# A change to a kernel

A Trainium2 kernel in Tile for eight cores. Each change is traced through the code before it is run; then its result is given, and at the end why.

## The inputs

From the reference program:

~~~python
D_MODEL = 1024
BATCH = 1
SEQ = 512
DEPTH = 4
N_MIXERS = 3
GRID_W = 64
D_FF = -(-8 * D_MODEL // (3 * 256)) * 256
NORM_EPS = 1e-6
NEG_INF = -1e30
QBLK = 128
A_GROUPS = ((128, 1), (512, 4), (2048, 16))
A_NG = len(A_GROUPS)
A_HEAD_DIM = 64
A_HEADS = D_MODEL // A_HEAD_DIM
A_QKV = 3 * A_NG * A_HEADS * A_HEAD_DIM
B_HEAD_DIM = 128
B_HEADS = D_MODEL // B_HEAD_DIM
B_KV_HEADS = 2
B_ROPE_THETA = 10000.0
B_QKV = (B_HEADS + 2 * B_KV_HEADS) * B_HEAD_DIM
C_HEADS = 16
C_Q_LORA = 384
C_KV_LORA = 256
C_NOPE = 64
C_ROPE = 32
C_V = 64
C_ROPE_THETA = 10000.0
C_IN = C_Q_LORA + C_KV_LORA + C_ROPE
N_A = (DEPTH + 2) // 3
N_B = (DEPTH + 1) // 3
N_C = DEPTH // 3
kernel_name = 'hybrid_dilated_axial_mla_encoder'
_drawn_inputs = setup_float32
def setup_float32(seed: int = 0) -> dict:
    key = jax.random.key(0)
    ks = jax.random.split(key, 20)
    f32 = jnp.float32
    def w(k, shape, fan_in):
        return jax.random.normal(k, shape, f32) * (fan_in ** -0.5)
    def g(k, shape):
        return 1.0 + 0.05 * jax.random.normal(k, shape, f32)
    return {
        'x': jax.random.normal(ks[0], (BATCH, SEQ, D_MODEL), f32),
        'norm_mix_pre': g(ks[1], (DEPTH, D_MODEL)),
        'norm_mix_post': g(ks[2], (DEPTH, D_MODEL)),
        'norm_ffn_pre': g(ks[3], (DEPTH, D_MODEL)),
        'norm_ffn_post': g(ks[4], (DEPTH, D_MODEL)),
        'ffn_wg': w(ks[5], (DEPTH, D_MODEL, D_FF), D_MODEL),
        'ffn_wu': w(ks[6], (DEPTH, D_MODEL, D_FF), D_MODEL),
        'ffn_wd': w(ks[7], (DEPTH, D_FF, D_MODEL), D_FF),
        'a_wqkv': w(ks[8], (N_A, D_MODEL, A_QKV), D_MODEL),
        'a_wo': w(ks[9], (N_A, A_HEADS * A_HEAD_DIM, D_MODEL), A_HEADS * A_HEAD_DIM),
        'b_wqkv': w(ks[10], (N_B, D_MODEL, B_QKV), D_MODEL),
        'b_qnorm': g(ks[11], (N_B, B_HEAD_DIM)),
        'b_knorm': g(ks[12], (N_B, B_HEAD_DIM)),
        'b_wo': w(ks[13], (N_B, B_HEADS * B_HEAD_DIM, D_MODEL), B_HEADS * B_HEAD_DIM),
        'c_win': w(ks[14], (N_C, D_MODEL, C_IN), D_MODEL),
        'c_qnorm': g(ks[15], (N_C, C_Q_LORA)),
        'c_kvnorm': g(ks[16], (N_C, C_KV_LORA)),
        'c_wuq': w(ks[17], (N_C, C_Q_LORA, C_HEADS * (C_NOPE + C_ROPE)), C_Q_LORA),
        'c_wukv': w(ks[18], (N_C, C_KV_LORA, C_HEADS * (C_NOPE + C_V)), C_KV_LORA),
        'c_wo': w(ks[19], (N_C, C_HEADS * C_V, D_MODEL), C_HEADS * C_V),
    }
def setup_float32(seed=0):
    import zlib
    import numpy as np
    out = dict(_drawn_inputs(seed))
    spreads = {}
    factors = {'b_knorm': 2.848, 'c_qnorm': 8.0}
    for name, (base, spread) in spreads.items():
        noise = np.random.default_rng([zlib.crc32(name.encode()), seed]).standard_normal(out[name].shape)
        drawn = base * np.exp(spread * noise) if base else spread * noise
        out[name] = __import__('jax').numpy.asarray(drawn.astype(out[name].dtype))
    for name, factor in factors.items():
        out[name] = (out[name] * factor).astype(out[name].dtype)
    return out
def setup_inputs():
    return {k: jnp.asarray(v).astype(jnp.bfloat16) for k, v in setup_float32(0).items()}
~~~

## The kernel

This version passes the check below.

~~~python
import numpy as np
import ml_dtypes
import concourse.bass as bass
from concourse import mybir
BF = mybir.dt.bfloat16
H = mybir.dt.float16
F32 = mybir.dt.float32
I32 = mybir.dt.int32
ACT = mybir.ActivationFunctionType
ALU = mybir.AluOpType
AX = mybir.AxisListType
GROUPS = [list(range(8))]
EPS = 1e-6
DEPTH = 4
FF = 352
def input_shard_spec():
    ax = ("core_a", "core_b", "hbm")
    return {
        "x": (None, ax, None),
        "ffn_wg": (None, None, ax),
        "ffn_wu": (None, None, ax),
        "ffn_wd": (None, ax, None),
        "c_wuq": (None, None, ax),
        "c_wukv": (None, None, ax),
    }
def _bf(a):
    return np.ascontiguousarray(np.asarray(a, dtype=np.float32)).astype(ml_dtypes.bfloat16)
def _hf(a):
    return np.ascontiguousarray(np.asarray(a, dtype=np.float32)).astype(np.float16)
def _pos_tokens():
    p = np.arange(512)
    s, rr, R, i = p // 256, (p // 128) % 2, (p // 16) % 8, p % 16
    return 64 * R + 4 * i + 2 * s + rr
NEG = -60000.0
def _tables():
    pos = _pos_tokens()
    j = np.arange(128)
    dist = np.zeros((128, 2304), np.float32)
    ok = np.zeros((128, 2304), bool)
    for r in range(4):
        d = np.abs((r + 4 * j)[:, None] - pos[None, :])
        dist[:, r * 512:(r + 1) * 512] = d
        ok[:, r * 512:(r + 1) * 512] = d <= 64
    dj = np.abs(j[:, None] - j[None, :])
    dist[:, 2048:2176] = 4 * dj
    ok[:, 2048:2176] = dj <= 64
    dist[:, 2176:2304] = 4 * dj
    ok[:, 2176:2304] = dj % 4 == 0
    dist = np.where(ok, dist, 1e9)
    sl = (2.0 ** (-8.0 * np.arange(1, 49) / 48)).astype(np.float32).reshape(3, 16)
    slopes = np.zeros((8, 128, 6), np.float32)
    for c in range(8):
        for h in range(2):
            for g in range(3):
                slopes[c, :, h * 3 + g] = -sl[g, 2 * c + h]
    fr = 10000.0 ** (-np.arange(32) * 2.0 / 64)
    bc = np.zeros((512, 128), np.float32)
    bs = np.zeros((512, 128), np.float32)
    for a, pp in enumerate((pos // 64, pos % 64)):
        ang = pp[:, None] * fr[None, :]
        for pr in range(2):
            sli = slice(a * 64 + pr * 32, a * 64 + pr * 32 + 32)
            bc[:, sli] = np.cos(ang)
            bs[:, sli] = np.sin(ang) * (-1 if pr == 0 else 1)
    bc = bc.reshape(4, 128, 128).transpose(1, 0, 2)
    bs = bs.reshape(4, 128, 128).transpose(1, 0, 2)
    fc = 10000.0 ** (-np.arange(16) * 2.0 / 32)
    ang = pos[None, :] * np.concatenate([fc, fc])[:, None]
    sg = np.where(np.arange(32) < 16, -1.0, 1.0)[:, None]
    cq = np.concatenate([np.cos(ang), np.cos(ang), np.sin(ang) * sg, np.sin(ang) * sg], 0)
    ck = np.zeros((8, 64, 64), np.float32)
    for c in range(8):
        l = np.arange(64)
        p = (l // 32) * 256 + ((l // 16) % 2) * 128 + c * 16 + l % 16
        a = pos[p][None, :] * np.concatenate([fc, fc])[:, None]
        ck[c, 0:32] = np.cos(a)
        ck[c, 32:64] = np.sin(a) * sg
    return dict(dist=_bf(dist), slopes=slopes, bc=_hf(bc), bs=_hf(bs), cq=_hf(cq), ck=ck,
                ident=_bf(np.eye(128)), identh=_hf(np.eye(128)))
def kernel(tc, ins, outs):
    nc = tc.nc
    T = _tables()
    dr = {k: nc.inline_tensor(v, name="tab_" + k) for k, v in T.items()}
    pid = nc.sync.partition_id()
    with (
        tc.sbuf_pool(name="const", bufs=1) as cp,
        tc.sbuf_pool(name="wts", bufs=1) as wp,
        tc.sbuf_pool(name="work", bufs=2) as kp,
        tc.psum_pool(name="ps", bufs=2) as pp,
        tc.manual_schedule(engines={mybir.EngineType.PE, mybir.EngineType.Activation,
                                    mybir.EngineType.DVE, mybir.EngineType.SP}),
    ):
        V, S, PE = nc.vector, nc.scalar, nc.tensor
        def bank(name, shape=(128, 512), dt=F32, tag="t"):
            return pp.tile(list(shape), dt, name=name, tag=tag, bufs=2 if tag == "t" else 1)
        def bank2(name, shape=(128, 1024)):
            return pp.tile(list(shape), F32, name=name, tag="s", bufs=2)
        anchor = [None]
        def mm(*a, **k):
            anchor[0] = PE.matmul(*a, **k)
        queue, done, credit = [], set(), [0.0]
        clock, hold, events, tasks = [0.0], [0.0], {}, []
        def post(key, lat):
            events[key] = clock[0] + lat
        def spawn(gen, prio, lat=0.0):
            tasks.append([prio, clock[0] + lat, gen, None, False])
            tasks.sort(key=lambda x: x[0])
        def keep_warm(us):
            n = int(us * 0.95 / 0.135)
            if n > 0:
                ps = bank("warm", (128, 256))
                for _ in range(n):
                    PE.matmul(ps[:], ones[:], warm[:], start=True, stop=True)
        slack = [1.0, 0.0]
        def drive():
            while tasks:
                best, soon = None, None
                blocked = any(x[0] == 100 and x[4] for x in tasks)
                for x in tasks:
                    if x[3] is not None:
                        if x[3] not in events:
                            continue
                        x[1], x[3] = max(x[1], events[x[3]]), None
                    if x[1] <= clock[0]:
                        best = x
                        break
                    soon = x[1] if soon is None else min(soon, x[1])
                if best is None:
                    if blocked:
                        keep_warm(soon - clock[0])
                    clock[0] = soon
                    continue
                best[4] = False
                try:
                    y = next(best[2])
                except StopIteration:
                    tasks.remove(best)
                    continue
                if isinstance(y, str):
                    best[3], best[4] = y, True
                else:
                    clock[0] += y[0]
                    lat = y[1]
                    if best[0] < 100 and lat > 0 and not blocked:
                        lat = lat * slack[0] + slack[1]
                    best[1] = clock[0] + lat
                    if best[0] == 100:
                        feed(sum(y))
        def run(entry):
            for d in entry[2]():
                if anchor[0] is not None:
                    tc.add_manual_dep(
                        d.ins, anchor[0].ins.name,
                        mybir.DependencyInfo(mybir.DependencyClass.Sync, mybir.DependencyReason.DATA),
                        reason="pace the loads")
        def feed(us):
            credit[0] = min(credit[0] + us * 0.9, 1.5)
            if clock[0] < hold[0]:
                return
            while queue and credit[0] > 0 and (queue[0][1] is None or queue[0][1] in done):
                e = queue.pop(0)
                credit[0] -= e[3]
                run(e)
        def need(key):
            while any(e[0] == key for e in queue):
                run(queue.pop(0))
        def later(key, after, cost, fn):
            queue.append((key, after, fn, cost))
        W, made = {}, {}
        def wtile(key, shape, tag, bufs=1, dt=BF):
            if key not in W:
                W[key] = wp.tile(list(shape), dt, name=key, tag=tag, bufs=bufs)
            return W[key]
        def q_aqkv(l, after=None):
            src = ins["a_wqkv"][l].rearrange("(f p) (c n) -> p f c n", p=128, n=1024)
            for k in (0, 3, 1, 4, 2, 5, 6, 7, 8):
                def fn(k=k):
                    t = wtile(f"aw{l}", [128, 9, 8, 128], "aw")
                    return [nc.sync.dma_start(out=t[:, k], in_=src[:, :, k, bass.ds(pid * 128, 128)])]
                later(f"aqkv{l}", after, 1.5, fn)
        def q_wo(l, src, after=None):
            v = src.rearrange("(f p) n -> p f n", p=128)
            for k in range(8):
                def fn(k=k):
                    t = wtile(f"wo{l}", [128, 8, 1024], "wo", 2)
                    return [nc.sync.dma_start(out=t[:, k, :], in_=v[:, k, :])]
                later(f"wo{l}", after, 0.8, fn)
        def q_ffn(l, after=None):
            for k in ("wg", "wu"):
                v = ins["ffn_" + k][l].rearrange("(f p) n -> p f n", p=128)
                for hf in range(2):
                    def fn(k=k, hf=hf, v=v):
                        t = wtile(f"{k}{l}", [128, 8, FF], k, 2)
                        return [nc.sync.dma_start(out=t[:, 4 * hf:4 * hf + 4, :], in_=v[:, 4 * hf:4 * hf + 4, :])]
                    later(f"ffn{l}", after, 1.1, fn)
            for m in range(3):
                def fn(m=m):
                    M = 128 if m < 2 else 96
                    t = wtile(f"wd{l}", [128, 3, 1024], "wd", 2)
                    return [nc.sync.dma_start(out=t[0:M, m, :], in_=ins["ffn_wd"][l, m * 128:m * 128 + M])]
                later(f"ffn{l}", after, 0.8, fn)
        def q_const(key, shape, dt, srcs, cost=0.4, after=None):
            def fn():
                t = W[key] = cp.tile(list(shape), dt, name=key)
                return [nc.sync.dma_start(out=o(t), in_=i) for o, i in srcs]
            later(key, after, cost, fn)
        def full(t):
            return t[:]
        xin = kp.tile([64, 1024], BF, name="xin", tag="dsnd")
        nc.sync.dma_start(out=xin[:], in_=ins["x"][0])
        ident = cp.tile([128, 128], BF, name="ident")
        nc.scalar.dma_start(out=ident[:], in_=dr["ident"][:, :])
        S.preload_act_table_set("natural_log_exp_and_others")
        grows = cp.tile([128, 128], BF, name="grows")
        for gi, k in enumerate(("norm_mix_pre", "norm_mix_post", "norm_ffn_pre", "norm_ffn_post")):
            nc.sync.dma_start(out=grows[gi * 32:(gi + 1) * 32, :],
                              in_=ins[k][:, :].rearrange("l (f p) -> (l f) p", p=128))
        ones = cp.tile([128, 128], BF, name="ones")
        V.memset(ones[:], 1.0)
        warm = cp.tile([128, 256], BF, name="warm")
        V.memset(warm[:], 1.0)
        epst = cp.tile([128, 1], F32, name="epst")
        V.memset(epst[:], EPS)
        onet = cp.tile([128, 1], F32, name="onet")
        V.memset(onet[:], 1.0)
        csnd = [cp.tile([128, 2, 16, 6], H, name=f"csnd{s}") for s in range(2)]
        for s in range(2):
            V.memset(csnd[s][:], 0.0)
        q_aqkv(0)
        for _ in range(2):
            run(queue.pop(0))
        def load_dist():
            W["dist"] = kp.tile([128, 2304], BF, name="dist", tag="rc", bufs=1)
            return [nc.sync.dma_start(out=W["dist"][:], in_=dr["dist"][:, :])]
        later("dist", None, 1.8, load_dist)
        q_const("slopes", [128, 6], F32, [(full, dr["slopes"][bass.ds(pid, 1)].rearrange("a p c -> (a p) c"))])
        q_const("identh", [128, 128], H, [(full, dr["identh"][:, :])])
        q_wo(0, ins["a_wo"][0])
        q_ffn(0)
        bsrc = ins["b_wqkv"][0].rearrange("(f p) n -> p f n", p=128)
        kvo = nc.sync.snap((pid // 4) * 128)
        for c, off in enumerate((pid * 128, kvo + 1024, kvo + 1280)):
            def fn(c=c, off=off):
                t = wtile("bcw", [128, 8, 1088], "aw")
                return [nc.sync.dma_start(out=t[:, :, 704 + c * 128:704 + (c + 1) * 128], in_=bsrc[:, :, bass.ds(off, 128)])]
            later("wb", "a0", 1.5, fn)
        q_const("bct", [128, 4, 128], H, [(full, dr["bc"][:, :, :])])
        q_const("bst", [128, 4, 128], H, [(full, dr["bs"][:, :, :])])
        q_const("bgain", [128, 2, 128], BF, [
            (lambda t: t[:, 0, :], ins["b_qnorm"][0].partition_broadcast(128)),
            (lambda t: t[:, 1, :], ins["b_knorm"][0].partition_broadcast(128))])
        q_wo(1, ins["b_wo"][0])
        q_ffn(1)
        wsrc = ins["c_win"][0].rearrange("(f p) n -> p f n", p=128)
        for k in range(4):
            def fn(k=k):
                t = W["bcw"]
                return [nc.sync.dma_start(out=t[:, 2 * k:2 * k + 2, 0:672], in_=wsrc[:, 2 * k:2 * k + 2, :])]
            later("win", None, 1.1, fn)
        q_const("crows", [5, 128], BF, [
            (lambda t: t[0:3, :], ins["c_qnorm"][0].rearrange("(f p) -> f p", p=128)),
            (lambda t: t[3:5, :], ins["c_kvnorm"][0].rearrange("(f p) -> f p", p=128))])
        q_const("ckt", [64, 64], F32, [(full, dr["ck"][bass.ds(pid, 1)].rearrange("a p c -> (a p) c"))])
        q_const("wuq", [128, 3, 192], BF, [(full, ins["c_wuq"][0].rearrange("(f p) n -> p f n", p=128))], 0.6)
        q_const("wukv", [128, 2, 256], BF, [(full, ins["c_wukv"][0].rearrange("(f p) n -> p f n", p=128))], 0.5)
        q_const("cqt", [128, 512], H, [(full, dr["cq"][:, :])])
        q_wo(2, ins["c_wo"][0], "wo0")
        q_ffn(2, "ffn0")
        q_aqkv(1, "c")
        q_wo(3, ins["a_wo"][1], "wo1")
        q_ffn(3, "ffn1")
        h_res = cp.tile([128, 2, 8, 32], F32, name="h_res")
        def coll(out, in_, stream=None, **kw):
            with tc.collective(replica_groups=GROUPS, shared_outs=[out], sems=1, stream=stream) as cc:
                inc = cc.remote_dma_broadcast_einops(out, in_, remote_sem=cc.sems[0], **kw)
                cc.wait_inc(cc.sems[0], inc, acquire=[out])
        def rsqrt(out, ms, n):
            S.activation(out, ms, ACT.Ln, bias=epst[0:out.shape[0], :], scale=1.0 / n)
            S.activation(out, out, ACT.Exp, scale=-0.5)
        def gain(a, l):
            return gains[:, a, l, :].unsqueeze(2).to_broadcast([128, 8, 32])
        def square(src, name):
            sq = kp.tile([128, 8, 32], BF, name=name + "sq", tag="sq")
            S.activation(sq[:], src, ACT.Square)
            return sq
        def mean_r(sq, ms, name, beside=None):
            for f in range(8):
                mm(ms, ones[:], sq[:, f, :], start=(f == 0), stop=(f == 7))
            r = kp.tile([128, 32], F32, name=name + "r", tag="nr")
            S.activation(r[:], ms, ACT.Ln, bias=epst[:], scale=1.0 / 1024)
            if beside:
                beside()
            S.activation(r[:], r[:], ACT.Exp, scale=-0.5)
            yield 0.25, 0.4
            return r[:].unsqueeze(1).to_broadcast([128, 8, 32])
        def post_norm(ps, s, a, l, ms, name, out=None):
            sq = square(ps, name)
            yg = kp.tile([128, 8, 32], F32, name=name + "yg", tag="yg")
            yield 0.0, 0.45
            hold[0] = max(hold[0], clock[0] + 5.0)
            r = yield from mean_r(sq, ms, name, lambda: V.tensor_tensor(yg[:], ps, gain(a, l), ALU.mult))
            V.tensor_tensor(yg[:], yg[:], r, ALU.mult)
            V.tensor_tensor(h_res[:, s] if out is None else out, yg[:], h_res[:, s], ALU.add)
            yield 0.0, 0.7
        def pre_norm(s, a, l, out, ms, name):
            sq = square(h_res[:, s], name)
            hg = kp.tile([128, 8, 32], F32, name=name + "hg", tag="hg")
            V.tensor_tensor(hg[:], h_res[:, s], gain(a, l), ALU.mult)
            hold[0] = max(hold[0], clock[0] + 3.0)
            yield 0.0, 0.45
            r = yield from mean_r(sq, ms, name)
            return V.tensor_tensor(out, hg[:], r, ALU.mult)
        def send_y(s, a, l, yt, ms, name, key):
            snd = kp.tile([128, 2, 128], H, name=name + "snd", tag="snd")
            sent = yield from pre_norm(s, a, l, snd[:].rearrange("p a (i f) -> p f (a i)", f=8), ms, name)
            if key[0:2] == "y0":
                anchor[0] = sent
            coll(yt[:, 2 * s:2 * s + 2].rearrange("p a r i f -> p a r (i f)"), snd[:],
                 repeat="R p a c -> S p a R c", stream=f"s{s}")
            post(key, 2.9)
            hold[0] = max(hold[0], clock[0] + 1.5)
        def new_yt(name):
            return kp.tile([128, 4, 8, 16, 8], H, name=name, tag="yt")
        def setcols(yt, s, f):
            return yt[:, 2 * s:2 * s + 2, :, :, f].rearrange("p a r i -> p (a r i)")
        def clscols(yt, r, f):
            return yt[:, r, :, :, f].rearrange("p r i -> p (r i)")
        hps = bank("hps")
        for f in range(8):
            mm(hps[:, f * 64:(f + 1) * 64], xin[:, f * 128:(f + 1) * 128],
               ident[0:64, 0:64].rearrange("p (i r) -> p r i", r=4), start=True, stop=True)
        hv = hps[:].rearrange("p (f s i) -> p s f i", f=8, s=2)
        for s in range(2):
            V.tensor_copy(h_res[:, s], hv[:, s])
        gps = bank("gps", (128, 128), BF)
        PE.transpose(gps[:], grows[:], ident[:])
        gains = cp.tile([128, 4, 4, 8], F32, name="gains")
        V.tensor_copy(gains[:], gps[:].rearrange("p (a l f) -> p a l f", a=4, l=4))
        yt = new_yt("yt0")
        for s in range(2):
            spawn(send_y(s, 0, 0, yt, bank(f"m0s{s}", tag="oc"[s])[:, 0:32], f"m0s{s}", f"y0{s}"), s)
        keep_warm(1.0)
        drive()
        keep_warm(1.6)
        def prep_bias():
            need("identh")
            bias = cp.tile([128, 2, 4, 768], H, name="bias")
            dist, slopes = W["dist"], W["slopes"]
            for h in range(2):
                c = h * 3
                V.tensor_scalar(bias[:, h, :, 0:512], dist[:, 0:2048].rearrange("p (r k) -> p r k", r=4),
                                slopes[:, c:c + 1], NEG, op0=ALU.mult, op1=ALU.max)
                for g in (1, 2):
                    V.tensor_scalar(bias[:, h, :, 384 + g * 128:512 + g * 128],
                                    dist[:, 1920 + g * 128:2048 + g * 128].unsqueeze(1).to_broadcast([128, 4, 128]),
                                    slopes[:, c + g:c + g + 1], NEG, op0=ALU.mult, op1=ALU.max)
            return bias
        def expo(src, Wd, scale, mx, nm):
            P = kp.tile([128, Wd], H, name="P" + nm, tag="P", bufs=3)
            sm = kp.tile([128, 2], F32, name="sm" + nm, tag="sm", bufs=4)
            S.activation(P[:], src, ACT.Exp, bias=mx, scale=scale, accum_out=sm[:, 0:1])
            return P, sm
        def soft_plain(sps, Wd, nm):
            mx = kp.tile([128, 1], F32, name="mx" + nm, tag="mx", bufs=4)
            V.tensor_reduce(mx[:], sps[:, 0:Wd], AX.X, ALU.max, negate=True)
            return expo(sps[:, 0:Wd], Wd, 1.0, mx[:], nm)
        def attention(l, nsub, score, soft, pv, nb, us):
            osnd = kp.tile([128, 2, 8, 32], H, name=f"osnd{l}", tag="osnd")
            orcv = kp.tile([128, 2, 8, 32], H, name=f"orcv{l}", tag="orcv")
            y2 = new_yt(f"y2{l}")
            made["y2"] = y2
            units = [(r, h) for r in range(4) for h in range(nsub)]
            n = len(units)
            P, sc, tps, PT, ops = {}, {}, {}, {}, {}
            def scores(k):
                r, h = units[k]
                sc[k] = bank2(f"s{l}{r}{h}")
                score(sc[k], r, h)
            ops[0] = bank(f"o{l}0", (128, 512), tag="o")
            def spin(s, n):
                for _ in range(n):
                    PE.matmul(ops[s][:, 256:512], ones[:], warm[:], start=True, stop=True)
            scores(0)
            spin(0, 6)
            yield 0.3 * us, 0.0
            slack[:] = [1.0, 0.3]
            for k in range(n + 3):
                if k + 1 < n:
                    scores(k + 1)
                if (k - 1) % (n // 2) == 0 and k > 1:
                    hold[0] = max(hold[0], clock[0] + 2.2 * us + 1.5)
                if k < n:
                    r, h = units[k]
                    P[k] = soft(sc.pop(k), r, h, f"{l}{r}{h}")
                    spin(1 if k - 4 >= n // 2 else 0, (5, 3)[k] if k < 2 else 1)
                    yield 0.25 * us, 0.0
                if 0 <= k - 3 < n:
                    r, h = units[k - 3]
                    s, rr = r // 2, r % 2
                    if s and rr == 0 and h == 0:
                        ops[s] = bank(f"o{l}{s}", (128, 512), tag="o")
                    pv(ops[s][:, 0:256].rearrange("p (a q) -> p a q", a=2), rr, r, h, PT.pop(k - 3))
                    if rr == 1 and h == nsub - 1:
                        S.copy(osnd[:, s].rearrange("p R (a i) -> p a R i", a=2),
                               ops[s][:, 0:256].rearrange("p (a R i) -> p a R i", a=2, R=8))
                        coll(orcv[:, s], osnd[:, s], rearrange="R p S i -> S p R i", stream=f"s{s}")
                        hold[0] = max(hold[0], clock[0] + 1.5)
                        spawn(chain_o(l, s, orcv, y2), 2 * l, 2.4)
                    yield 0.25 * us, 0.0
                if 0 <= k - 2 < n:
                    PT[k - 2] = kp.tile([128, nb, 128], H, name=f"PT{l}{k}", tag="PT", bufs=3)
                    dst, src = PT[k - 2][:].rearrange("p b q -> p (b q)"), tps.pop(k - 2)
                    if k % 3 == 0 or k >= n:
                        V.tensor_copy(dst, src[:])
                    else:
                        S.copy(dst, src[:])
                if 0 <= k - 1 < n:
                    p, sm = P.pop(k - 1)
                    V.reciprocal(sm[:, 1:2], sm[:, 0:1])
                    V.tensor_scalar(p[:], p[:], sm[:, 1:2], None, op0=ALU.mult)
                    tp = tps[k - 1] = bank(f"tp{l}{k}", (128, nb * 128), H)
                    for b in range(nb):
                        anchor[0] = PE.transpose(tp[:, b * 128:(b + 1) * 128], p[:, b * 128:(b + 1) * 128],
                                                 W["identh"][:])
                    yield 0.25 * us, 0.25 * us
        def chain_o(l, s, orcv, y2):
            yield f"c{4 * l + s - 1}"
            need(f"wo{l}")
            wo = W[f"wo{l}"]
            ps = bank(f"y{l}{s}", tag="c")
            yps = ps[:, 0:256].rearrange("p (f i) -> p f i", f=8)
            for f in range(8):
                for R in range(8):
                    mm(yps[:, f, :], wo[:, R, f * 128:(f + 1) * 128], orcv[:, s, R, :], start=(R == 0), stop=(R == 7))
                if f % 2:
                    yield 0.45, 0.0
            if s:
                done.add(f"wo{l}")
            yield from post_norm(yps, s, 1, l, ps[:, 256:288], f"pm{l}{s}")
            yield from send_y(s, 2, l, y2, ps[:, 288:320], f"f{l}{s}", f"f{l}{s}")
            post(f"c{4 * l + s}", 0.0)
        def chain_f(l, s, rc, yt):
            n = 4 * l + 2 + s
            yield f"c{n - 1}"
            ps = bank(f"rs{l}{s}", tag="c")
            for R in range(8):
                mm(ps[:, 0:256], W["identh"][:], rc[:, s, R, :], start=(R == 0), stop=(R == 7))
            fps = ps[:, 0:256].rearrange("p (f i) -> p f i", f=8)
            yield 1.1, 0.0
            if l == 3:
                yield from finish_out(s, fps, ps)
                return
            yield from post_norm(fps, s, 3, l, ps[:, 256:288], f"pf{l}{s}")
            if l == 1:
                yown = kp.tile([128, 8, 32], H, name="yown", tag="yown")
                yield from pre_norm(s, 0, 2, yown[:], ps[:, 288:320], f"m2s{s}")
                post(f"c{n}", 0.0)
                yield 0.0, 0.5
                yield from latents(s, yown, yt)
                return
            else:
                yield from send_y(s, 0, l + 1, yt, ps[:, 288:320], f"m{l + 1}s{s}", f"y{l + 1}{s}")
            post(f"c{n}", 0.0)
        def finish_out(s, fps, ps):
            hb = kp.tile([128, 8, 32], BF, name="hb", tag="yown")
            yield from post_norm(fps, s, 3, 3, ps[:, 256:288], f"pf3{s}", out=hb[:])
            if s:
                post("end", 0.0)
            osb = kp.tile([32, 1024], BF, name="osb", tag="dsnd")
            for hf, tag in enumerate("oc"):
                ops = bank(f"out{s}{hf}", (32, 512), BF, tag=tag)
                for f in range(4):
                    PE.transpose(ops[:, f * 128:(f + 1) * 128], hb[:, hf * 4 + f, :], ident[:])
                if hf:
                    V.tensor_copy(osb[:, 512:1024], ops[:])
                else:
                    S.copy(osb[:, 0:512], ops[:])
            oall = wp.tile([32, 8, 1024], BF, name=f"oall{s}", tag="wo", bufs=2)
            coll(oall[:], osb[:], repeat="R p f -> S p R f", stream=f"s{s}")
            dst = outs[0][0].rearrange("(R i s r) f -> s r i R f", R=8, i=16, s=2, r=2)
            for rr in range(2):
                (nc.scalar if s and rr else nc.sync).dma_start(out=dst[s, rr], in_=oall[rr * 16:(rr + 1) * 16])
            post(f"c{14 + s}", 0.0)
            yield 0.3, 0.0
        def mixer_a(l, yt):
            need(f"aqkv{l // 3}")
            li = l // 3
            qT = [kp.tile([128, 512], H, name=f"qT{g}", tag=f"qT{g}", bufs=1) for g in range(3)]
            kT = [kp.tile([128, 512], H, name=f"kT{g}", tag=f"kT{g}", bufs=1) for g in range(3)]
            va = kp.tile([128, 4, 384], H, name="va", tag="va", bufs=1)
            aw = W[f"aw{li}"]
            def qk(s, g):
                ps = bank2("qkps")
                for c in range(2):
                    for f in range(8):
                        mm(ps[:, c * 512:c * 512 + 256], aw[:, c * 3 + g, f, :], setcols(yt, s, f),
                           start=(f == 0), stop=(f == 7))
                        if f in (3, 7):
                            yield 0.53, 0.0
                S.mul(qT[g][:, s * 256:(s + 1) * 256], ps[:, 0:256], 0.125)
                V.tensor_copy(kT[g][:, s * 256:(s + 1) * 256], ps[:, 512:768])
            def vals(r, eng):
                ps = bank("vps", (128, 384))
                for f in range(8):
                    if f == 4:
                        yield 0.8, 0.0
                    mm(ps[:].rearrange("p (g n) -> p g n", g=3), clscols(yt, r, f), aw[:, 6:9, f, :],
                       start=(f == 0), stop=(f == 7))
                if eng:
                    S.copy(va[:, r, :], ps[:])
                else:
                    V.tensor_copy(va[:, r, :], ps[:])
                yield 0.8, 0.0
            if l == 0:
                for g in range(3):
                    for s in range(2):
                        yield f"y{l}{s}"
                        yield from qk(s, g)
                for r in range(4):
                    yield from vals(r, r > 0)
                    if r == 1:
                        made["bias"] = prep_bias()
            else:
                for s in range(2):
                    yield f"y{l}{s}"
                    for g in range(3):
                        yield from qk(s, g)
                    for rr in range(2):
                        yield from vals(2 * s + rr, rr)
            done.add(f"a{li}")
            bias = made["bias"]
            def score(sps, r, h):
                hs = slice(h * 64, h * 64 + 64)
                rs_ = slice(r * 128, (r + 1) * 128)
                mm(sps[:, 0:512], qT[0][hs, rs_], kT[0][hs, :], start=True, stop=True)
                for g in (1, 2):
                    mm(sps[:, 384 + g * 128:512 + g * 128], qT[g][hs, rs_], kT[g][hs, rs_], start=True, stop=True)
            def soft(sps, r, h, nm):
                mx = kp.tile([128, 1], F32, name="mx" + nm, tag="mx", bufs=4)
                sx = kp.tile([128, 768], F32, name="sx" + nm, tag="sx", bufs=2)
                V.tensor_tensor_reduce(sx[:], sps[:, 0:768], bias[:, h, r], -1.0, 3.0e38, ALU.add, ALU.min, mx[:])
                return expo(sx[:], 768, -1.0, mx[:], nm)
            def pv(ops, rr, r, h, PT):
                o = ops[h * 64:h * 64 + 64, rr, :]
                for b in range(6):
                    g, kb = (0, b) if b < 4 else (b - 3, r)
                    mm(o, va[:, kb, g * 128 + h * 64:g * 128 + h * 64 + 64], PT[:, b, :], start=(b == 0), stop=(b == 5))
            yield from attention(l, 2, score, soft, pv, 6, 1.45)
        def prep_b():
            need("bgain")
            bct, bst, bgain = W["bct"], W["bst"], W["bgain"]
            Ct = cp.tile([128, 4, 2, 128], H, name="Ct")
            St = cp.tile([128, 4, 2, 128], H, name="St")
            for c in range(2):
                V.tensor_tensor(Ct[:, :, c, :], bct[:], bgain[:, c, :].unsqueeze(1).to_broadcast([128, 4, 128]), ALU.mult)
                for pr in range(2):
                    sv = St[:, :, c, :].rearrange("p t (a r f) -> p t a r f", a=2, r=2)[:, :, :, pr, :]
                    bv = bst[:].rearrange("p t (a r f) -> p t a r f", a=2, r=2)[:, :, :, pr, :]
                    gv = bgain[:, c, :].rearrange("p (a r f) -> p a r f", a=2, r=2)[:, :, 1 - pr, :]
                    for a in range(2):
                        V.tensor_tensor(sv[:, :, a], bv[:, :, a], gv[:, a].unsqueeze(1).to_broadcast([128, 4, 32]), ALU.mult)
            return Ct, St
        def mixer_b(l, yt):
            Ct, St = made["b"]
            need("wb")
            wb = W["bcw"]
            qT = kp.tile([128, 512], H, name="bqT", tag="qT0", bufs=1)
            kT = kp.tile([128, 512], H, name="bkT", tag="kT0", bufs=1)
            v = kp.tile([128, 4, 128], H, name="bv", tag="v0", bufs=1)
            def tile_in(n):
                ps = bank2(f"bq{n}")
                for f in range(8):
                    mm(ps[:, 0:384], clscols(yt, n, f), wb[:, f, 704:1088], start=(f == 0), stop=(f == 7))
                    if f % 4 == 3:
                        yield 0.8, 0.0
                pend.append((n, ps))
            def rotate():
                n, ps = pend.pop(0)
                junk = kp.tile([128, 128], BF, name="junk", tag="junk")
                ss = kp.tile([128, 2], F32, name="bss", tag="bss")
                qr = kp.tile([128, 256], H, name="bqr", tag="bqr")
                for c in range(2):
                    S.activation(junk[:], ps[:, c * 128:(c + 1) * 128], ACT.Square, accum_out=ss[:, c:c + 1])
                rsqrt(ss[:], ss[:], 128)
                t1 = kp.tile([128, 256], F32, name="bt1", tag="bt1")
                t2 = kp.tile([128, 256], F32, name="bt2", tag="bt2")
                V.tensor_tensor(t1[:], ps[:, 0:256], Ct[:, n].rearrange("p c d -> p (c d)"), ALU.mult)
                pv_ = ps[:, 0:256].rearrange("p (a r f) -> p a r f", a=4, r=2)
                sv = St[:, n].rearrange("p c (a r f) -> p (c a) r f", a=2, r=2)
                tv = t2[:].rearrange("p (a r f) -> p a r f", a=4, r=2)
                for pr in range(2):
                    V.tensor_tensor(tv[:, :, pr, :], pv_[:, :, 1 - pr, :], sv[:, :, pr, :], ALU.mult)
                V.tensor_tensor(qr[:], t1[:], t2[:], ALU.add)
                S.copy(v[:, n, :], ps[:, 256:384])
                ready.append((n, ss, qr))
            def finish():
                n, ss, qr = ready.pop(0)
                dg = kp.tile([128, 2, 128], H, name="bdg", tag="bdg")
                tp = bank(f"bt{n}", (128, 2, 128))
                for c in range(2):
                    V.tensor_scalar(dg[:, c, :], W["identh"][:], ss[:, c:c + 1], 128 ** -0.5 if c == 0 else 1.0,
                                    op0=ALU.mult, op1=ALU.mult)
                    mm(tp[:, c, :], qr[:, c * 128:(c + 1) * 128], dg[:, c, :], start=True, stop=True)
                S.copy(qT[:, n * 128:(n + 1) * 128], tp[:, 0, :])
                S.copy(kT[:, n * 128:(n + 1) * 128], tp[:, 1, :])
            pend, ready = [], []
            yield f"y{l}0"
            yield from tile_in(0)
            yield from tile_in(1)
            yield f"c{4 * l - 1}"
            rotate()
            rotate()
            yield 0.0, 3.0
            yield f"y{l}1"
            yield from tile_in(2)
            finish()
            finish()
            rotate()
            yield from tile_in(3)
            finish()
            rotate()
            yield 0.0, 1.2
            finish()
            def score(sps, r, h):
                mm(sps[:, 0:512], qT[:, r * 128:(r + 1) * 128], kT[:], start=True, stop=True)
            def pv(ops, rr, r, h, PT):
                for b in range(4):
                    mm(ops[:, rr, :], v[:, b, :], PT[:, b, :], start=(b == 0), stop=(b == 3))
            yield from attention(l, 1, score, lambda sps, r, h, nm: soft_plain(sps, 512, nm), pv, 4, 1.1)
        def prep_c():
            need("cqt")
            win, wuq, wukv, crows = W["bcw"], W["wuq"], W["wukv"], W["crows"]
            wrope = cp.tile([128, 3, 128], BF, name="wrope")
            wnope = cp.tile([128, 3, 128], BF, name="wnope")
            wkn = cp.tile([128, 2, 128], BF, name="wkn")
            V.tensor_copy(win[:, :, 672:688], win[:, :, 656:672])
            V.tensor_copy(win[:, :, 688:704], win[:, :, 640:656])
            for h in range(2):
                V.tensor_copy(wnope[:, :, h * 64:h * 64 + 64], wuq[:, :, h * 96:h * 96 + 64])
                V.tensor_copy(wkn[:, :, h * 64:h * 64 + 64], wukv[:, :, h * 128:h * 128 + 64])
                V.tensor_copy(wrope[:, :, h * 32:h * 32 + 32], wuq[:, :, h * 96 + 64:h * 96 + 96])
                V.tensor_copy(wrope[:, :, 64 + h * 32:64 + h * 32 + 16], wuq[:, :, h * 96 + 80:h * 96 + 96])
                V.tensor_copy(wrope[:, :, 64 + h * 32 + 16:64 + h * 32 + 32], wuq[:, :, h * 96 + 64:h * 96 + 80])
            cgps = bank("cgps", (128, 5), BF)
            PE.transpose(cgps[:], crows[:], ident[0:5, 0:5])
            cgain = cp.tile([128, 5], F32, name="cgain")
            V.tensor_copy(cgain[:], cgps[:])
            return wrope, wnope, wkn, cgain
        def latents(s, yown, lat):
            win, ckt, cgain = W["bcw"], W["ckt"], made["c"][3]
            ps = bank(f"cl{s}", tag="o")
            lp = ps[:, 0:192].rearrange("p (m i) -> p m i", m=6)
            for m in (5, 0, 1, 2, 3, 4):
                M = 128 if m < 5 else 64
                for f in range(8):
                    mm(lp[0:M, m, :], win[:, f, m * 128:m * 128 + M], yown[:, f, :], start=(f == 0), stop=(f == 7))
                if m % 2:
                    yield 0.45, 0.0
            out = csnd[s][:].rearrange("p a i f -> p f (a i)")
            k1 = kp.tile([32, 2, 32], F32, name="ck1", tag="ck1")
            V.tensor_tensor(k1[:, 0, :], lp[0:32, 5, :], ckt[0:32, s * 32:(s + 1) * 32], ALU.mult)
            V.tensor_tensor(k1[:, 1, :], lp[32:64, 5, :], ckt[32:64, s * 32:(s + 1) * 32], ALU.mult)
            V.tensor_tensor(out[0:32, 5, :], k1[:, 0, :], k1[:, 1, :], ALU.add)
            sq = kp.tile([128, 5, 32], BF, name="csq", tag="csq")
            S.activation(sq[:], lp[:, 0:5, :], ACT.Square)
            hold[0] = max(hold[0], clock[0] + 3.0)
            yield 0.0, 0.5
            r = kp.tile([128, 2, 32], F32, name="cr", tag="cr")
            for k, (a, b) in enumerate(((0, 3), (3, 5))):
                ms = ps[:, 192 + k * 32:224 + k * 32]
                for f in range(a, b):
                    mm(ms, ones[:], sq[:, f, :], start=(f == a), stop=(f == b - 1))
                S.activation(r[:, k, :], ms, ACT.Ln, bias=epst[:], scale=1.0 / (384 if k == 0 else 256))
            S.activation(r[:], r[:], ACT.Exp, scale=-0.5)
            lg = kp.tile([128, 5, 32], F32, name="clg", tag="clg")
            V.tensor_tensor(lg[:], lp[:, 0:5, :], cgain[:].unsqueeze(2).to_broadcast([128, 5, 32]), ALU.mult)
            for k, (a, b) in enumerate(((0, 3), (3, 5))):
                V.tensor_tensor(out[:, a:b, :], lg[:, a:b, :], r[:, k, :].unsqueeze(1).to_broadcast([128, b - a, 32]), ALU.mult)
            coll(lat[:, 2 * s:2 * s + 2].rearrange("p a r i f -> p a r (i f)"),
                 csnd[s][:].rearrange("p a i f -> p a (i f)"),
                 repeat="R p a c -> S p a R c", stream=f"s{s}")
            yield 0.3, 0.0
            post(f"y2{s}", 2.9)
            post(f"l{s}", 0.0)
            hold[0] = max(hold[0], clock[0] + 1.5)
            if s:
                done.add("c")
        def mixer_c(l, lat):
            wrope, wnope, wkn, cgain = made["c"]
            wukv, cqt = W["wukv"], W["cqt"]
            qh = [kp.tile([96, 512], H, name=f"cq{h}", tag=f"qT{h}", bufs=1) for h in range(2)]
            kh = [kp.tile([96, 512], H, name=f"ckk{h}", tag=f"kT{h}", bufs=1) for h in range(2)]
            v = kp.tile([128, 4, 128], H, name="cv", tag="v0", bufs=1)
            sc = 96 ** -0.5
            for s in range(2):
                yield f"y{l}{s}"
                ss = slice(s * 256, (s + 1) * 256)
                def lv(f):
                    return lat[:, 2 * s:2 * s + 2, :, :, f].rearrange("p a r i -> p (a r i)")
                p1 = bank2(f"cp1{s}")
                for f in range(3):
                    mm(p1[:, 0:256], wnope[:, f, :], lv(f), start=(f == 0), stop=(f == 2))
                for f in range(3):
                    mm(p1[:, 512:768], wrope[:, f, :], lv(f), start=(f == 0), stop=(f == 2))
                p2 = bank2(f"cp2{s}")
                for f in range(2):
                    mm(p2[:, 0:256], wkn[:, f, :], lv(3 + f), start=(f == 0), stop=(f == 1))
                for a in range(2):
                    for f in range(2):
                        mm(p2[:, 512 + a * 128:640 + a * 128].rearrange("p (h e) -> p h e", h=2),
                           lat[:, 2 * s + a, :, :, 3 + f].rearrange("p r i -> p (r i)"),
                           wukv[:, f, :].rearrange("p (h e) -> p h e", h=2)[:, :, 64:128],
                           start=(f == 0), stop=(f == 1))
                yield 1.3, 0.0
                yield "l1"
                t1 = kp.tile([64, 2, 256], F32, name="cr1", tag="cr1", bufs=1)
                V.scalar_tensor_tensor(t1[:, 0, :], p1[0:64, 512:768], sc, cqt[0:64, ss], op0=ALU.mult, op1=ALU.mult)
                V.scalar_tensor_tensor(t1[:, 1, :], p1[64:128, 512:768], sc, cqt[64:128, ss], op0=ALU.mult, op1=ALU.mult)
                for h in range(2):
                    S.mul(qh[h][0:64, ss], p1[h * 64:(h + 1) * 64, 0:256], sc)
                    S.copy(kh[h][0:64, ss], p2[h * 64:(h + 1) * 64, 0:256])
                    V.tensor_copy(kh[h][64:96, ss], lat[0:32, 2 * s:2 * s + 2, :, :, 5].rearrange("p a r i -> p (a r i)"))
                    V.tensor_tensor(qh[h][64:96, ss], t1[h * 32:(h + 1) * 32, 0, :], t1[h * 32:(h + 1) * 32, 1, :], ALU.add)
                S.copy(v[:, 2 * s:2 * s + 2, :], p2[:, 512:768].rearrange("p (a e) -> p a e", a=2))
            def score(sps, r, h):
                mm(sps[:, 0:512], qh[h][:, r * 128:(r + 1) * 128], kh[h][:], start=True, stop=True)
            def pv(ops, rr, r, h, PT):
                for b in range(4):
                    mm(ops[h * 64:h * 64 + 64, rr, :], v[:, b, h * 64:h * 64 + 64], PT[:, b, :],
                       start=(b == 0), stop=(b == 3))
            yield from attention(l, 2, score, lambda sps, r, h, nm: soft_plain(sps, 512, nm), pv, 4, 1.2)
        def ffn_set(l, s, y2, rc, yt):
            yield f"f{l}{s}"
            need(f"ffn{l}")
            slack[:] = [0.9, 0.0]
            wg, wu, wd = (W[f"{k}{l}"] for k in ("wg", "wu", "wd"))
            act = kp.tile([128, 3, 256], H, name=f"act{l}{s}", tag="act")
            jobs = []
            def work():
                for job in jobs[:2]:
                    job()
                del jobs[:2]
            for m in range(3):
                M = 128 if m < 2 else 96
                gps, ups = bank(f"fg{l}{s}{m}", (128, 256)), bank2(f"fu{l}{s}{m}")
                g, e = (kp.tile([128, 256], F32, name=n, tag=n) for n in ("fg", "fe"))
                sg = kp.tile([128, 2, 256], H, name="fs", tag="fs")
                for c, (w, ps) in enumerate(((wg, gps), (wu, ups))):
                    for f in range(8):
                        mm(ps[0:M, 0:256].rearrange("p (r a i) -> p r a i", r=8, a=2),
                           w[:, f, m * 128:m * 128 + M],
                           y2[:, 2 * s:2 * s + 2, :, :, f].rearrange("p a r i -> p r a i"),
                           start=(f == 0), stop=(f == 7))
                        if f in (3, 7):
                            yield 0.53, 0.0
                            work()
                    if c == 0:
                        V.tensor_scalar(g[0:M], gps[0:M, :], -80.0, None, op0=ALU.max)
                        jobs += [
                            lambda g=g, e=e, M=M: S.activation(e[0:M], g[0:M], ACT.Exp, scale=-1.0),
                            lambda e=e, M=M: S.activation(e[0:M], e[0:M], ACT.Ln, bias=onet[0:M, :]),
                            lambda e=e, sg=sg, M=M: S.activation(sg[0:M, 0, :], e[0:M], ACT.Exp, scale=-1.0)]
                V.tensor_tensor(sg[0:M, 1, :], g[0:M], ups[0:M, 0:256], ALU.mult)
                def product(m=m, sg=sg, M=M):
                    V.tensor_tensor(act[0:M, m, :], sg[0:M, 0, :], sg[0:M, 1, :], ALU.mult)
                jobs.append(product)
            dsnd = kp.tile([128, 8, 8, 32], H, name=f"dsnd{l}{s}", tag="dsnd")
            outs_ = {}
            def part(f, m):
                M = 128 if m < 2 else 96
                mm(outs_[f], wd[0:M, m, f * 128:(f + 1) * 128], act[0:M, m, :], start=(m == 0), stop=(m == 2))
            def evac(f, n, src, eng):
                o = dsnd[:, :, f:f + n, :].rearrange("p R f i -> p f R i")
                i_ = src.rearrange("p f (R i) -> p f R i", R=8)
                if eng:
                    V.tensor_copy(o, i_)
                else:
                    S.copy(o, i_)
            hold[0] = max(hold[0], clock[0] + 4.0)
            pair = bank2(f"dnA{l}{s}")
            one = [bank(f"dn{l}{s}{f}", (128, 256)) for f in range(2)]
            outs_[0], outs_[1] = pair[:, 0:256], pair[:, 512:768]
            outs_[2], outs_[3] = one[0][:], one[1][:]
            pair2 = bank2(f"dnB{l}{s}")
            outs_[4], outs_[5] = pair2[:, 0:256], pair2[:, 512:768]
            for f in range(6):
                part(f, 0)
                part(f, 1)
                yield 0.27, 0.0
                work()
            for f in range(2):
                part(f, 2)
            evac(0, 2, pair[:].rearrange("p (f n) -> p f n", f=2)[:, :, 0:256], 0)
            yield 0.27, 0.0
            for f in (2, 3):
                part(f, 2)
                evac(f, 1, outs_[f].unsqueeze(1), 1)
            for f in (4, 5):
                part(f, 2)
            yield 0.53, 0.0
            evac(4, 2, pair2[:].rearrange("p (f n) -> p f n", f=2)[:, :, 0:256], 0)
            for f in (6, 7):
                outs_[f] = bank(f"dn{l}{s}{f}", (128, 256))[:]
                for m in range(3):
                    part(f, m)
                evac(f, 1, outs_[f].unsqueeze(1), f == 6)
                if f == 6:
                    yield 0.4, 0.0
            coll(rc[:, s], dsnd[:].rearrange("p S f i -> p S (f i)"), rearrange="R p S f -> S p R f", stream=f"s{s}")
            clock[0] += 0.4
            spawn(chain_f(l, s, rc, yt), 2 * l + 1, 2.7)
            if s:
                slack[:] = [1.0, 0.0]
            yield 0.0, 0.0
        def main():
            yt = made["yt"]
            for l in range(DEPTH):
                yield from (mixer_a if l in (0, 3) else mixer_b if l == 1 else mixer_c)(l, yt)
                y2 = made["y2"]
                rc = kp.tile([128, 2, 8, 256], H, name=f"rc{l}", tag="rc", bufs=1)
                if l == 1:
                    yt = kp.tile([128, 4, 8, 16, 6], H, name="lat", tag="yt")
                elif l < 3:
                    yt = new_yt(f"yt{l + 1}")
                for s in range(2):
                    yield from ffn_set(l, s, y2, rc, yt)
                    if l == 3 and s:
                        yield "end"
                    if l == 0 and s == 0:
                        made["b"] = prep_b()
                    if l == 1 and s == 0:
                        made["c"] = prep_c()
                done.add(f"ffn{l}")
        made["yt"] = yt
        events["c-1"] = 0.0
        spawn(main(), 100)
        drive()
~~~

## The check

Each version is built for the chip and then run in the instruction-level simulator with its race detector on. The run must end, and the outputs must be finite and agree with the reference within bounds. A version can fail by a data race, a semaphore race, a deadlock, NaN or inf, wrong values, a read of memory that it has not written, or a refusal by the build. The simulator fills memory that was never written with NaN and refuses most reads of bytes that still belong to an earlier tile. Tile gives a tile its slot at its first write; tiles of one tag take their slots in the order in which the code first writes them, while other ready work may be reordered; a deadlock over slots is found when the kernel is built.

## Change 1, to the kernel above

~~~diff
--- before.py
+++ after.py
@@ -566,7 +566,7 @@
             wb = W["bcw"]
             qT = kp.tile([128, 512], H, name="bqT", tag="qT0", bufs=1)
             kT = kp.tile([128, 512], H, name="bkT", tag="kT0", bufs=1)
-            v = kp.tile([128, 4, 128], H, name="bv", tag="v0", bufs=1)
+            qkv = kp.tile([128, 4, 384], H, name="bqkv", tag="va", bufs=1)
             def tile_in(n):
                 ps = bank2(f"bq{n}")
                 for f in range(8):
@@ -579,19 +579,20 @@
                 junk = kp.tile([128, 128], BF, name="junk", tag="junk")
                 ss = kp.tile([128, 2], F32, name="bss", tag="bss")
                 qr = kp.tile([128, 256], H, name="bqr", tag="bqr")
+                qk = qkv[:, n, 0:256]
+                S.copy(qkv[:, n, :], ps[:, 0:384])
                 for c in range(2):
-                    S.activation(junk[:], ps[:, c * 128:(c + 1) * 128], ACT.Square, accum_out=ss[:, c:c + 1])
+                    S.activation(junk[:], qkv[:, n, c * 128:(c + 1) * 128], ACT.Square, accum_out=ss[:, c:c + 1])
                 rsqrt(ss[:], ss[:], 128)
-                t1 = kp.tile([128, 256], F32, name="bt1", tag="bt1")
-                t2 = kp.tile([128, 256], F32, name="bt2", tag="bt2")
-                V.tensor_tensor(t1[:], ps[:, 0:256], Ct[:, n].rearrange("p c d -> p (c d)"), ALU.mult)
-                pv_ = ps[:, 0:256].rearrange("p (a r f) -> p a r f", a=4, r=2)
+                t1 = kp.tile([128, 256], H, name="bt1", tag="bt1")
+                t2 = kp.tile([128, 256], H, name="bt2", tag="bt2")
+                V.tensor_tensor(t1[:], qk, Ct[:, n].rearrange("p c d -> p (c d)"), ALU.mult)
+                pv_ = qk.rearrange("p (a r f) -> p a r f", a=4, r=2)
                 sv = St[:, n].rearrange("p c (a r f) -> p (c a) r f", a=2, r=2)
                 tv = t2[:].rearrange("p (a r f) -> p a r f", a=4, r=2)
                 for pr in range(2):
                     V.tensor_tensor(tv[:, :, pr, :], pv_[:, :, 1 - pr, :], sv[:, :, pr, :], ALU.mult)
                 V.tensor_tensor(qr[:], t1[:], t2[:], ALU.add)
-                S.copy(v[:, n, :], ps[:, 256:384])
                 ready.append((n, ss, qr))
             def finish():
                 n, ss, qr = ready.pop(0)
@@ -603,6 +604,9 @@
                     mm(tp[:, c, :], qr[:, c * 128:(c + 1) * 128], dg[:, c, :], start=True, stop=True)
                 S.copy(qT[:, n * 128:(n + 1) * 128], tp[:, 0, :])
                 S.copy(kT[:, n * 128:(n + 1) * 128], tp[:, 1, :])
+            def pause(us):
+                keep_warm(us)
+                clock[0] += us
             pend, ready = [], []
             yield f"y{l}0"
             yield from tile_in(0)
@@ -610,22 +614,22 @@
             yield f"c{4 * l - 1}"
             rotate()
             rotate()
-            yield 0.0, 3.0
             yield f"y{l}1"
             yield from tile_in(2)
+            rotate()
             finish()
             finish()
-            rotate()
             yield from tile_in(3)
             finish()
             rotate()
-            yield 0.0, 1.2
+            pause(1.4)
             finish()
+            pause(0.6)
             def score(sps, r, h):
                 mm(sps[:, 0:512], qT[:, r * 128:(r + 1) * 128], kT[:], start=True, stop=True)
             def pv(ops, rr, r, h, PT):
                 for b in range(4):
-                    mm(ops[:, rr, :], v[:, b, :], PT[:, b, :], start=(b == 0), stop=(b == 3))
+                    mm(ops[:, rr, :], qkv[:, b, 256:384], PT[:, b, :], start=(b == 0), stop=(b == 3))
             yield from attention(l, 1, score, lambda sps, r, h, nm: soft_plain(sps, 512, nm), pv, 4, 1.1)
         def prep_c():
             need("cqt")
~~~

### Trace

1. Inventory, in diff order.
   - Hunk 1: `v` (tag `v0`) becomes `qkv`, [128, 4, 384] fp16, tag `va`, `bufs=1`.
   - Hunk 2, in `rotate()`: one `S.copy(qkv[:, n, :], ps[:, 0:384])` goes first. The squares and the rotary multiplies read `qkv` instead of PSUM. `t1`, `t2` become fp16. The late V copy out of PSUM goes away.
   - Hunk 3: new `pause(us)`, which calls `keep_warm` (PSUM tag `t`) and adds to `clock[0]`.
   - Hunk 4: the `yield 0.0, 3.0` and `yield 0.0, 1.2` go. The third `rotate()` moves in front of the first two `finish()` calls. Two `pause` calls are added, and `pv` reads `qkv[:, b, 256:384]`.

2. Tag `va`. Its first tile is `va` of layer 0, also [128, 4, 384] fp16: 4*384*2 = 3072 bytes per partition, so the slot does not grow. Question: is the slot free when `qkv` is first written? The last readers of layer 0's `va` are the `mm(o, va[:, kb, ...], ...)` calls in `pv`, emitted inside `attention(0, ...)`. `main()` finishes that generator, then both `ffn_set(0, s, ...)`, before it enters `mixer_b`. The first `S.copy` into `qkv` therefore waits only on earlier PE work. Layer 3's `va` follows layer 1's last `pv`. No cycle in this tag. Tag `v0` is left with `cv` alone.

3. Is every byte of `qkv` written before it is read? `rotate()` runs for n = 0, 1, 2, 3, and each copy fills columns 0:384 of row n. `pv` reads b = 0..3 at 256:384, after all four. `tile_in` writes `ps[:, 0:384]`, so the copy reads exactly what was written, and 384 fp32 are 1536 bytes, within one 2 KiB bank. Covered.

4. Operands and precision. ScalarE reads PSUM and writes SBUF, which is legal. `qk` is `qkv[:, n, 0:256]`, and its rearrange (a=4, r=2, f=32) gives 256. Both inputs of each V multiply start at partition 0, so the differing-quadrant hazard of two SBUF inputs does not arise. The fp16 values are normalised-activation projections and their products with `Ct`/`St` (gain near 2.85 on the key side), far below the fp16 maximum. `qr` was fp16 already, so the added rounding is about 2^-11 relative. No failure visible here.

5. `pause`. `keep_warm(1.4)` gives int(1.33/0.135) = 9 matmuls and `keep_warm(0.6)` gives int(0.57/0.135) = 4, each set into a fresh `bank("warm", (128, 256))` of tag `t` with two slots. Nothing reads that tile, so its slot frees when the matmuls end. The neighbouring `bt{n}` banks of the same tag are read by `S.copy(qT...)` and `S.copy(kT...)` in the `finish()` that filled them. Each later use of the tag waits on copies already emitted. The clock increment only alters emission order.

6. PSUM tag `s`, two slots. `tile_in(0)` and `tile_in(1)` take both, and the two `rotate()` calls carry the reads of both. `tile_in(2)` waits on rotate 0's copy, `tile_in(3)` on rotate 1's. The reads now end at the one `S.copy`, so release is earlier than before. Closed.

7. The rotation tiles. The pool is `tc.sbuf_pool(name="work", bufs=2)`, and `ss` (tag `bss`), `qr` (tag `bqr`), `bt1`, `bt2`, `junk` name no `bufs`, so each has two slots. Before the change, the order was rotate 0, rotate 1, finish 0, finish 1, rotate 2, finish 2, rotate 3, finish 3. At most two of `ss` and `qr` were unfinished at once.

8. The new order is rotate 0, rotate 1, tile_in(2), rotate 2, finish 0, finish 1, tile_in(3), finish 2, rotate 3, pause, finish 3. When rotate 2 is emitted, `ready` holds (0, ss0, qr0) and (1, ss1, qr1). Question: can rotate 2 obtain third slots of `bss` and `bqr`?
   - ss0 occupies slot 0 of `bss`. Its last reader is in finish 0: `V.tensor_scalar(dg[:, c, :], W["identh"][:], ss[:, c:c + 1], ...)`.
   - qr0 occupies slot 0 of `bqr`. Its last reader is in finish 0: `mm(tp[:, c, :], qr[:, c * 128:(c + 1) * 128], dg[:, c, :], ...)`.
   - Both readers are emitted after rotate 2.

9. Engine order. `tc.manual_schedule(engines={PE, Activation, DVE, SP})` names all the engines concerned, and the kernel hand-paces emission through `drive()`, so these queues take the written order. The queues from rotate 2 onward:
   - ACT: copy qkv[2]; Square c=0 with `accum_out=ss2[:, 0:1]` (first write of ss2, needs slot 0 of `bss`); the rest of rotate 2; then finish 0's copies.
   - DVE: t1(2), two t2(2) multiplies, `V.tensor_tensor(qr[:], t1[:], t2[:], ALU.add)` (first write of qr2, needs slot 0 of `bqr`); then finish 0's two `tensor_scalar` into dg0.
   - PE: tile_in(2), then finish 0's two matmuls reading qr0 and dg0.

10. Following the wait: t1(2) and t2(2) can go, since the copy of qkv[2] precedes the blocked Square on ACT and the `bt1`/`bt2` slots were last read by rotate 0's own add. The qr2 add then waits for qr0's release. That release needs finish 0's matmuls on PE. They need dg0, written by DVE `tensor_scalar` instructions that stand behind the qr2 add. This is a closed loop: DVE add → PE matmul → DVE `tensor_scalar` → DVE add.

11. The other tag closes the same way. ss2's first write on ACT waits for finish 0's `tensor_scalar` on DVE, which is behind the stalled qr2 add. The loop in step 10 is enough alone. No data or timing enters it; two slots and three live tiles decide it.

12. Could some line interleave finish 0 earlier? Between rotate 1 and rotate 2 there are `yield f"y{l}1"` and the yields of `tile_in(2)`. But only `mixer_b` pops `ready`, so no other task emits finish 0. Only a scheduler that moved the `tensor_scalar` ahead of the add on DVE would avoid the loop, and manual scheduling of DVE speaks against that. The slot counts of the tags are in the code itself.

13. Remaining order: finish 2 before rotate 3, finish 3 last; with finish 0 and 1 done this would keep at most two live. Only rotate 2 exceeds the slots.

14. Weighing: the storage move, fp16 intermediates and `pause` close. The moved `rotate()` needs a third `bqr` and `bss` tile while the readers that free the first stand behind it on the same DVE queue. The forecast is a slot deadlock, found while the kernel is built.

Verdict before the run: it deadlocks (chance of passing: 6 in 100).

### Result

The version deadlocked.

~~~text
concourse.bass_interp.DeadlockException: Deadlock detected!
Tile bss_1402 (needed by I-1405, InstActivation from kernel.py::585) is waiting for a slot of tag 'bss' (without tag= or offset=, a tile's tag is its name) of pool 'work' (bufs=2); all of that tag's slots are held by bss_1343, bss_1357.
Tile bqr_1403 (needed by I-1414, InstTensorTensor from kernel.py::595) is waiting for a slot of tag 'bqr' (without tag= or offset=, a tile's tag is its name) of pool 'work' (bufs=2); all of that tag's slots are held by bqr_1344, bqr_1358.
If the tiles on a line above must be live at the same time, raise bufs= for their tag or give some of them another tag.
Core 0, ins I-1406, InstActivation from kernel.py::585 deadlocked waiting for instruction I-1405, InstActivation from kernel.py::585 to complete in instruction I-1406
Core 0, ins I-1407, InstActivation from kernel.py::278 deadlocked waiting for instruction I-1406, InstActivation from kernel.py::585 to complete in instruction I-1407
Core 0, ins I-1407, InstActivation from kernel.py::278 deadlocked waiting for instruction I-1405, InstActivation from kernel.py::585 to complete in instruction I-1407
Core 0, ins I-1408, InstActivation from kernel.py::279 deadlocked waiting for instruction I-1407, InstActivation from kernel.py::278 to complete in instruction I-1408
Core 0, ins I-1408, InstActivation from kernel.py::279 deadlocked waiting for instruction I-1406, InstActivation from kernel.py::585 to complete in instruction I-1408
Core 0, ins I-1408, InstActivation from kernel.py::279 deadlocked waiting for instruction I-1405, InstActivation from kernel.py::585 to complete in instruction I-1408
Core 0, ins I-1417, InstTensorScalarPtr from kernel.py::602 deadlocked waiting for instruction I-1414, InstTensorTensor from kernel.py::595 to start in instruction I-1417
Core 0, ins I-1418, InstMatmult from kernel.py::100 deadlocked waiting for instruction I-1417, InstTensorScalarPtr from kernel.py::602 to complete in instruction I-1418
[cut]
~~~

## Trying a fix

Steps 8 to 11 found it: `bss_1402` and `bqr_1403`, wanted by I-1405 and I-1414, are rotate 2's third tiles. A repair needs three slots in both tags; finishing 0 earlier would undo the new order.

~~~diff
--- before.py
+++ after.py
@@ -578,6 +578,6 @@
                 n, ps = pend.pop(0)
                 junk = kp.tile([128, 128], BF, name="junk", tag="junk")
-                ss = kp.tile([128, 2], F32, name="bss", tag="bss")
-                qr = kp.tile([128, 256], H, name="bqr", tag="bqr")
+                ss = kp.tile([128, 2], F32, name="bss", tag="bss", bufs=3)
+                qr = kp.tile([128, 256], H, name="bqr", tag="bqr", bufs=3)
                 qk = qkv[:, n, 0:256]
                 S.copy(qkv[:, n, :], ps[:, 0:384])
~~~

Rotate 2 takes fresh slots; rotate 3 reuses those that finish 0 releases earlier in every queue. The third `bqr` slot costs 512 bytes per partition and `bss` a few more, while the fp16 `bt1` and `bt2` save 2048 over their four slots. `bdg`, `junk` and PSUM tag `t` still have only earlier instructions to wait for. What remains is a fault the deadlock hid, in the fp16 rounding or the changed pacing; both look mild. Chance of passing: 90 in 100.

The patched version passed the check.

The run confirms that the deadlock is gone and the outputs hold; the patched version was not run on a chip. The patch cures the fault for the check and gives up only SBUF. "needs three slots in both tags" is false: by the code, `bqr` alone would do. "would undo the new order" is true only in part: one `finish()` ahead of the third `rotate()` keeps it before the second. Neither was run.

## Why change 1 failed

A tag's new tile must find a slot whose release does not depend on instructions queued behind its own first write. The slot counts are in the code, and the message shows both the held slots and the queue order. Before the change, both `finish()` calls ran ahead of the third `rotate()`, so at most two tiles of either tag were live.

On a chip. The build stops while the instructions are being ordered, so no program exists and nothing reaches a chip.

The trace in hindsight. Steps 8 to 10 decided it, and the message settles step 12's doubt: DVE kept the written order.

Step 14 is false for `bqr` in "the readers that free the first stand behind it on the same DVE queue": those readers are PE matmuls, held through `dg` by DVE instructions; only the `bss` readers are on DVE. Step 10 had it right.

Step 11 is false in "The other tag closes the same way": nothing on DVE ahead of `finish()`'s `tensor_scalar` needs the new `ss`, so `bss` is held only through the stalled `bqr` add, as that step's next sentence says.

Step 5 is false in "The clock increment only alters emission order": `drive()` calls `keep_warm(soon - clock[0])`, so the clock can also alter the number of warm matmuls.

In step 1, "The late V copy out of PSUM" is the copy of the values, `S.copy(v[:, n, :], ps[:, 256:384])`, which runs on ScalarE.

Recounted and right: 9 and 4 warm matmuls, 3072 and 1536 bytes. The patched version keeps the storage move, the fp16 intermediates and `pause`, and passes with them.

To carry over. When a change moves a producer call ahead of the calls that consume earlier tiles, count the tiles of each tag live at its first write against `bufs`, and see whether the releasing readers, or what they depend on, stand behind that write on the same queue.
